# A change to a kernel

A Trainium2 kernel in raw Bass. Each change is traced through the code before it is run; then its result is given, and at the end why.

## The inputs

From the reference program:

~~~python
D_MODEL = 1024
BATCH = 1
SEQ = 256
DEPTH = 1
HEAD_DIM = 64
N_HEADS = D_MODEL // HEAD_DIM
N_HEADS_MOBA = N_HEADS // 2
N_HEADS_DIL = N_HEADS - N_HEADS_MOBA
MOBA_BLOCK = 256
MOBA_TOPK = 3
Q_BLOCK = 128
DILATED_BRANCHES = ((128, 1), (512, 4), (2048, 16))
D_FF = ((8 * D_MODEL // 3 + 255) // 256) * 256
ROPE_THETA = 10000.0
RMS_EPS = 1e-6
NEG_INF = -1e30
ATTN_SCALE = 1.0 / math.sqrt(HEAD_DIM)
kernel_name = "hybrid_moba_dilated_parallel_heads"
_drawn_inputs = setup_inputs
def setup_inputs(seed: int = 0) -> dict:
    key = jax.random.key(seed)
    ks = jax.random.split(key, 12)
    f32 = jnp.float32
    x = jax.random.normal(ks[0], (BATCH, SEQ, D_MODEL), f32)
    attn_norm = 1.0 + 0.02 * jax.random.normal(ks[1], (D_MODEL,), f32)
    w_in = jax.random.normal(ks[2], (D_MODEL, 3 * D_MODEL), f32) * D_MODEL ** -0.5
    moba_out_norm = 1.0 + 0.02 * jax.random.normal(ks[3], (N_HEADS_MOBA * HEAD_DIM,), f32)
    dil_out_norm = 1.0 + 0.02 * jax.random.normal(ks[4], (N_HEADS_DIL * HEAD_DIM,), f32)
    w_out = jax.random.normal(ks[5], (D_MODEL, D_MODEL), f32) * D_MODEL ** -0.5
    ffn_norm = 1.0 + 0.02 * jax.random.normal(ks[6], (D_MODEL,), f32)
    w_gate = jax.random.normal(ks[7], (D_MODEL, D_FF), f32) * D_MODEL ** -0.5
    w_up = jax.random.normal(ks[8], (D_MODEL, D_FF), f32) * D_MODEL ** -0.5
    w_down = jax.random.normal(ks[9], (D_FF, D_MODEL), f32) * D_FF ** -0.5
    final_norm = 1.0 + 0.02 * jax.random.normal(ks[10], (D_MODEL,), f32)
    return {"x": x, "attn_norm": attn_norm, "w_in": w_in,
            "moba_out_norm": moba_out_norm, "dil_out_norm": dil_out_norm,
            "w_out": w_out, "ffn_norm": ffn_norm, "w_gate": w_gate,
            "w_up": w_up, "w_down": w_down, "final_norm": final_norm}
def setup_inputs(seed=0):
    import zlib
    import numpy as np
    out = dict(_drawn_inputs(seed))
    spreads = {}
    factors = {'moba_out_norm': 5.565, 'dil_out_norm': 5.325, 'ffn_norm': 4.907, 'final_norm': 2.935}
    for name, (base, spread) in spreads.items():
        noise = np.random.default_rng([zlib.crc32(name.encode()), seed]).standard_normal(out[name].shape)
        drawn = base * np.exp(spread * noise) if base else spread * noise
        out[name] = __import__('jax').numpy.asarray(drawn.astype(out[name].dtype))
    for name, factor in factors.items():
        out[name] = (out[name] * factor).astype(out[name].dtype)
    return out
~~~

## The kernel

This version passes the check below. Parts that the changes do not touch are left out, as marked.

~~~python
import concourse.bass as bass
from concourse import mybir
from contextlib import ExitStack
SEQ, D_MODEL, HEAD_DIM, D_FF = 256, 1024, 64, 2816
EPS = 1e-6
MEAN_SCALE = D_MODEL ** -0.5
P = 128
SH = SEQ // P
KT = D_MODEL // P
NB = 512
GW = D_MODEL // 2
GH = GW // HEAD_DIM
HPAIRS = GH // 2
WARM = 8
SINGLES = KT
RING = 12
QUAD = 4
NQ = RING // QUAD
FC = 256
NCH = D_FF // FC
FT = FC // P
QKV_BLOCKS = 6 * KT
# ... lines 23 to 29 left out
OUT_BLOCKS = KT * D_MODEL // NB
GU_BLOCKS = KT
DOWN_BLOCKS = FT * D_MODEL // NB
STEP_BLOCKS = GU_BLOCKS + DOWN_BLOCKS
FFN0 = QKV_BLOCKS + OUT_BLOCKS
STEP1 = FFN0 + GU_BLOCKS
LAG_HI, LAG_LO = 2, 4
BLOCKS = FFN0 + NCH * STEP_BLOCKS
PAIRS = BLOCKS // 2
G_PAIRS = GU_BLOCKS // 2
STEP1_PAIR = STEP1 // 2
HR = STEP1 // RING
EARLY_HI = (RING + QUAD) // 2
TURN_BANK = (4, 5), (4, 6)
VALUE_BANK = 7, 6
SCORE_BANKS = (4, 5), (4, 5), (6, 7)
NH = NB // 2
SC_TILES = 6
RAW_B12, RAW_B11, RAW_B21, RAW_B22, RAW_P, RAW_Q, RAW_R, RAW_S = range(8)
# ... lines 49 to 58 stand in the diff
GU_BANK = 4
GU_FIRST = (4, 5), (6, 7)
COLUMNS = (0, 0), (0, 1), (1, 0), (1, 1), (0, 2), (1, 2)
QKV_AT = {gw: n for n, gw in enumerate(COLUMNS)}
SQUARES, LANDINGS = 3, 6
ROOM = (LANDINGS + SQUARES) * NB + 2 * D_MODEL
DRAW = ROOM - 8 * NB
SQ = 32
JS = P // SQ
# ... lines 68 to 168 left out
def build(nc, x, first, weights, final_norm, table, out):
# ... lines 170 to 172 left out
    with ctx:
        def sb(name, shape, dt=f32):
            return ctx.enter_context(nc.sbuf_tensor(name, shape, dt))
        def sem(name):
            return ctx.enter_context(nc.semaphore(name))
        front = sb("front", [P, FRONT_W])
        raw = sb("raw", [P, RING, NB])
        w_hi = sb("w_hi", [P, RING, NB], f32r)
        w_lo = sb("w_lo", [P, RING, NB], f32r)
# ... lines 182 to 185 left out
        h_hi = sb("h_hi", [P, 2, 8, P], f32r)
        h_lo = sb("h_lo", [P, 2, 8, P], f32r)
        xs = sb("xs", [P, SH, D_MODEL])
# ... lines 189 to 210 left out
        ssq = sb("ssq", [P, 10])
        ssq2 = sb("ssq2", [P, 10])
# ... lines 213 to 219 left out
        turned_sums = nc.dram_tensor("turned_sums", (2 * SH, SQ, P), f32, kind="Internal")
# ... lines 221 to 225 left out
        h_sums = room[:, 2 * NB:3 * NB].rearrange("p (x i b) -> p x i b", x=4, b=SQ)
        up = room[:, 3 * NB:4 * NB].rearrange("p (s f) -> p s f", s=SH)
        part_p1, part_u, part_w, part_v = probs[:, 1, :], probs[:, 2, :], probs[:, 3, :], room[:, 4 * NB:5 * NB]
        down_raw = room[:, DRAW:ROOM].rearrange("p (b n) -> p b n", n=NB)
        down_hi = o_hi[:].rearrange("p a s -> p (a s)").rearrange("p (b n) -> p b n", n=NB)
# ... lines 231 to 248 stand in the diff
            if c % 2 == 0:
                return tuple(w[:, QUAD + k:QUAD + k + n, :] for w in (w_hi, w_lo))
            if k < QUAD:
                return tuple(w[:, k:k + n, :] for w in (w_hi, w_lo))
            return tuple(w[:, k - QUAD:k - QUAD + n, :] for w in (more_hi, more_lo))
# ... lines 254 to 268 left out
        bank = [ctx.enter_context(nc.psum_tensor(f"bank{i}", [P, NB], f32)) for i in range(8)]
        placed = h_turned.rearrange("p i (x b) -> p x i b", b=SQ)
# ... lines 271 to 273 left out
        raw_full = [sem(f"raw_full{i}") for i in range(RING // 2)]
# ... lines 275 to 284 left out
        hi_ready = sem("hi_ready")
        lo_ready = sem("lo_ready")
# ... lines 287 to 322 left out
        res_done = sem("res_done")
        gu_done = sem("gu_done")
# ... lines 325 to 329 left out
        ht_hi = sem("ht_hi")
        ht_lo = sem("ht_lo")
# ... lines 332 to 334 left out
        in_down = sem("in_down")
        w_sum = sem("w_sum")
        down_hi_ready = sem("down_hi_ready")
        down_lo_ready = sem("down_lo_ready")
        down_done = sem("down_done")
        part_done = sem("part_done")
# ... lines 341 to 346 stand in the diff
        fin_ready = sem("fin_ready")
        fin_dve = sem("fin_dve")
        out_sent = sem("out_sent")
        RSTD_ORDER = ["attn", "o0", "o1", "ffn", "final"]
        rstd_count = {n: i + 1 for i, n in enumerate(RSTD_ORDER)}
        block = ctx.enter_context(nc.Block())
        def place(T, i):
            return landed[:, T % LANDINGS, i, :], p_squares[i * SQ:(i + 1) * SQ, T % SQUARES, :, :]
        @block.sync
        def _(sp):
            def pair(q, pos, h):
                first = 2 * h
                sp.dma_start(raw[:, pos * QUAD + first:pos * QUAD + first + 2, :].rearrange("p b n -> p (b n)"),
                             weights[bass.ds(q - FIRST_QUADS, 1), :, first * NB:(first + 2) * NB]
                             .rearrange("q p n -> (q p) n")).then_inc(raw_full[2 * pos + h], 16)
            word = 0
            for i, to in enumerate(first_dst):
                words = P * to.shape[1]
                sp.dma_start(to, first[word:word + words].rearrange("(p n) -> p n", p=P)).then_inc(in_first[i], 16)
# ... lines 366 to 369 left out
            for h in range(2):
                sp.wait_ge(lo_ready, h + 1)
                pair(NQ, 0, h)
            for s in range(SH):
                sp.dma_start(xs[:, s, :], x[0, s * P:(s + 1) * P, :]).then_inc(in_x[s], 16)
            for pos in range(1, NQ):
                for h in range(2):
                    sp.wait_ge(lo_ready, 2 * pos + h + 1)
# ... lines 378 to 464 left out
        def _(pe):
            def three_pass(dst, a_hi, a_lo, slot, first, last):
                return three_products(dst, a_hi, a_lo, w_hi[:, slot, :], w_lo[:, slot, :], first, last)
            def three_products(dst, a_hi, a_lo, w1, w2, first, last):
                pe.matmul(dst, a_hi, w1, start=first, stop=False)
                pe.matmul(dst, a_hi, w2, start=False, stop=False)
                return pe.matmul(dst, a_lo, w1, start=False, stop=last)
            def x_turn(j):
                dst = bank[4 + j]
# ... lines 474 to 479 left out
            def item(it):
# ... lines 481 to 495 left out
                elif kind == "score":
# ... lines 497 to 500 left out
                    done = (g * 3 + u) * 2
# ... lines 502 to 506 left out
                    for i in range(NB // keys):
                        for r in range(2):
                            head = attention_tile(2 * u + r)[1][i]
                            rows = slice(64 * r, 64 * r + 64)
                            dst = bank[SCORE_BANKS[u][r]][:, i * keys:(i + 1) * keys]
# ... lines 512 to 521 left out
                elif kind == "values":
# ... lines 523 to 534 left out
                    for i in range(NB // keys):
                        for b in range(kb):
                            for r in range(2):
                                T, head = g * SC_TILES + 2 * u + r, attention_tile(2 * u + r)[1][i]
                                x = i * kb + b
                                dst = bank[VALUE_BANK[half]][64 * r:64 * r + 64, head // 2 * P:(head // 2 + 1) * P]
# ... lines 541 to 572 left out
            def qkv_block(i):
# ... lines 574 to 585 left out
                for s in range(SH):
                    cols = slice(s * P, (s + 1) * P)
# ... lines 588 to 590 left out
            def out_block(i, s):
# ... lines 592 to 602 left out
                k, cols = g * 4 + kk, slice(s * P, (s + 1) * P)
# ... lines 604 to 619 left out
            def gate_up(c, k, s):
                cols = slice(s * P, (s + 1) * P)
                w1, w2 = gate_up_at(c, k, 1)
                dst = gate_up_bank(c, s)
                ins = three_products(dst[:], x_hi[:, k, cols], x_lo[:, k, cols], w1[:, 0, :], w2[:, 0, :],
                                     k == 0, k == KT - 1)
                if k == KT - 1:
                    ins.then_inc(gu_done, 1)
            def gate_up_half(c, s, h):
                for k in range(QUAD * h, QUAD * h + QUAD):
                    if s == 0 and k % 2 == 0:
                        pe.wait_ge(lo_ready, STEP1_PAIR + (c - 1) * G_PAIRS + k // 2 + 1)
                    gate_up(c, k, s)
# ... lines 633 to 639 stand in the diff
                    pe.wait_ge(down_lo_ready, parts_made(c, part))
# ... lines 641 to 646 stand in the diff
                if c == 0:
                    pe.wait_ge(evacuated, 4)
                hi, lo = second_forms_at(c)
# ... lines 650 to 655 stand in the diff
                pe.wait_ge(evacuated, 2 * NCH)
                for t in range(FT):
                    for s in range(SH):
                        ins = pe.transpose(bank[GU_BANK][:, (t * SH + s) * P:(t * SH + s + 1) * P],
# ... lines 660 to 700 stand in the diff
                        pe.wait_ge(lo_ready, FFN0 // 2 + k // 2 + 1)
                    pe.wait_ge(xt_lo, KT + k + 1)
                if k == 0 and s == 1:
# ... lines 704 to 706 left out
            for k in range(QUAD):
# ... lines 708 to 712 left out
            for s in range(SH):
                for k in range(QUAD, KT):
# ... lines 715 to 718 left out
            pe.wait_ge(res_done, 8)
            def step(c):
                pe.wait_ge(evacuated, 2 * c if c > 2 else 1)
# ... lines 722 to 731 stand in the diff
        @block.scalar
        def _(act):
            act.wait_ge(warm_ready, 1)
            act.activation(warm_out[:, 0:1], warm[:, 0:1], ACT.Exp)
            def ring_loads(p):
                return 16 * (p // (RING // 2) + (0 if p % (RING // 2) < SINGLES // 2 else 1))
            def split_hi(slot, pos, loads, done):
                act.wait_ge(raw_full[pos], loads)
                if done is not None:
                    act.wait_ge(blk_done, done)
                act.activation(w_hi[:, slot:slot + 2, :], raw[:, slot:slot + 2, :], ACT.Copy).then_inc(hi_ready, 1)
            def split_single(b):
                act.wait_ge(in_first[w_load[b]], 16)
                act.activation(w_hi[:, b, :], first_w[b], ACT.Copy).then_inc(hi_ready if b % 2 else hi_single, 1)
            def split_pair(p):
                split_hi(2 * p % RING, p % (RING // 2), ring_loads(p), 2 * p - 10 if p >= RING // 2 else None)
# ... lines 748 to 754 left out
            def sum_squares(src, width, dst, scale=1.0):
# ... lines 756 to 758 left out
                act.activation(junk[:, 0:width], src, ACT.Square, scale=scale,
                               accum_out=dst).then_inc(sq_done, 1)
# ... lines 761 to 783 left out
            def item(it):
# ... lines 785 to 798 left out
                elif kind == "turn":
# ... lines 800 to 803 left out
                    src = bank[TURN_BANK[qk_i][s]][:].rearrange("p (h s) -> p h s", h=HPAIRS)
                    scale = 1.0 if qk_i else HEAD_DIM ** -0.5
                    if s == 0:
                        act.activation(qkT_first[:, qk_i, :, :], src, ACT.Copy, scale=scale).then_inc(qk_first, 1)
                        act.wait_ge(qk_first, 2 * g + qk_i + 1)
                        src, scale = qkT_first[:, qk_i, :, :], 1.0
# ... lines 810 to 850 left out
            def gate_up_hi(c, j):
                p = STEP1_PAIR + (c - 1) * G_PAIRS + j
                act.wait_ge(raw_full[j], ring_loads(STEP1_PAIR + j) + 16 * (c - 1))
                if c == 1:
                    act.wait_ge(blk_done, FFN0)
                else:
                    act.wait_ge(gu_done, 2 * c - 2)
                act.activation(gate_up_at(c, 2 * j, 2)[0], raw[:, 2 * j:2 * j + 2, :], ACT.Copy).then_inc(hi_ready, 1)
            def evacuate(c, s):
                if c == 0 and s == 0:
                    act.wait_ge(rstd_ready, rstd_count["ffn"])
                    act.wait_ge(valued, SC_TILES)
                act.wait_ge(gu_done, 2 * c + s + 1)
                if c:
                    act.wait_ge(hid_ready, SH * (c - 1) + s + 1)
                src = gate_up_bank(c, s)
                act.activation(silu[:, s, :], src[:, 0:FC], ACT.Silu, scale=rstd[:, 6 + s:7 + s])
                act.activation(up[:, s, :], src[:, FC:2 * FC], ACT.Copy,
                               scale=rstd[:, 6 + s:7 + s]).then_inc(evacuated, 1)
            def hidden_hi(c):
# ... lines 871 to 878 stand in the diff
                               h_sums, ACT.Copy).then_inc(ht_hi, 1)
            def down_first_hi(c, part):
                if part:
                    act.wait_ge(w_sum, 3 * c + 1)
                else:
                    act.wait_ge(in_down, 16 * c + 16)
# ... lines 885 to 910 stand in the diff
                               ACT.Copy).then_inc(last_hi, 1)
            gate_up_hi(1, 1)
            item(("ffnturn", 2))
            item(("ffnturn", 3))
            gate_up_hi(1, 2)
            residual_squares(1)
            act.activation(warm_out[:, 1:2], warm[:, 0:1], ACT.Silu)
            gate_up_hi(1, 3)
            evacuate(0, 0)
            evacuate(0, 1)
            act.dma_start(gain_out, final_norm.partition_broadcast(P)).then_inc(in_gout, 16)
            gate_up_hi(2, 0)
            gate_up_hi(2, 1)
            down_first_hi(0, 0)
            gate_up_hi(2, 2)
            hidden_hi(0)
            gate_up_hi(2, 3)
            down_first_hi(0, 1)
            evacuate(1, 0)
            hidden_sums_hi(0)
            evacuate(1, 1)
            gate_up_hi(3, 0)
            gate_up_hi(3, 1)
            gate_up_hi(3, 2)
            evacuate(2, 0)
            hidden_hi(1)
            hidden_sums_hi(1)
            down_second_hi(0)
            gate_up_hi(3, 3)
            evacuate(2, 1)
            def step(c):
# ... lines 942 to 979 stand in the diff
                sum_squares(xs[:, s, cols], cols.stop - cols.start, dst[:, 8 + s:9 + s], MEAN_SCALE)
            def finish(n):
                act.wait_ge(rstd_ready, rstd_count["final"])
# ... lines 983 to 995 stand in the diff
            act.dma_start(out[0, P:2 * P, 0:NB], normed[:, 1, 0, :]).then_inc(out_sent, 16)
        @block.vector
        def _(dve):
            dve.memset(warm[:], 0.0).then_inc(warm_ready, 1)
            dve.memset(rsums[:], 1.0).then_inc(inverted, 1)
            def split_lo(slot, ready):
                dve.wait_ge(hi_ready, ready)
                dve.tensor_tensor(w_lo[:, slot:slot + 2, :], raw[:, slot:slot + 2, :],
                                  w_hi[:, slot:slot + 2, :].bitcast(f32), ALU.subtract).then_inc(lo_ready, 1)
            def split_pair(p):
                split_lo(2 * p % RING, p + 1)
            def ffn_turn(n):
                dve.wait_ge(xt_hi, KT - 1 + 2 * n + 2)
                for a in range(2):
                    k = 2 * n + a
                    dve.scalar_tensor_tensor(x_lo[:, k, :], bank[4 + n][:, a * SEQ:(a + 1) * SEQ],
                                             gain[:, G_FFN + k:G_FFN + k + 1], x_hi[:, k, :].bitcast(f32),
                                             ALU.mult, ALU.subtract).then_inc(xt_lo, 1)
            def first_lo(k):
# ... lines 1015 to 1017 left out
                dve.scalar_tensor_tensor(x_lo[:, k, :], first_x[k], gain[:, G_ATTN + k:G_ATTN + k + 1],
                                         x_hi[:, k, :].bitcast(f32), ALU.mult, ALU.subtract).then_inc(xt_lo, 1)
            dve.wait_ge(in_first[0], 16)
            dve.tensor_scalar(x_hi[:, 0, :], first_x[0], first_gain[:, G_ATTN:G_ATTN + 1], None, ALU.mult).then_inc(x0_hi, 1)
            for b in range(SINGLES):
                if QKV_ORDER[b][0] == 0:
                    first_lo(QKV_ORDER[b][1])
                dve.wait_ge(*((hi_ready, b // 2 + 1) if b % 2 else (hi_single, b // 2 + 1)))
# ... lines 1026 to 1029 left out
            def rotate(g, w, s):
                n = g * 4 + w * 2 + s
                j = QKV_AT[g, w]
                src = bank[2 * (j % 2) + s][:].rearrange("p (h d) -> p h d", h=GH)
# ... lines 1034 to 1053 left out
            def item(it):
# ... lines 1055 to 1063 left out
                elif kind == "turn":
                    _, g, qk_i, s = it
                    at = (slice(None), qk_i, slice(None), slice(s * P, (s + 1) * P))
# ... lines 1067 to 1119 left out
                elif kind == "olo":
                    _, g, s = it
                    dve.wait_ge(ot_hi, g * 2 + s + 1)
                    for k in range(KT // 2):
                        col = G_MIX + 4 * g + k
                        at = (slice(None), g * 4 + k, slice(s * P, (s + 1) * P))
# ... lines 1126 to 1128 left out
                elif kind == "residual":
                    g, n = it[1] // 2, it[1] % 2
                    dve.wait_ge(blk_done, QKV_BLOCKS + 8 * g + 4 * n + 4)
                    for s in range(SH):
# ... lines 1133 to 1135 left out
                        cols = xs[:, s, n * NB:(n + 1) * NB]
# ... lines 1137 to 1145 left out
            def gate_up_lo(c, j):
                dve.wait_ge(hi_ready, STEP1_PAIR + (c - 1) * G_PAIRS + j + 1)
                hi, lo = gate_up_at(c, 2 * j, 2)
                dve.tensor_tensor(lo, raw[:, 2 * j:2 * j + 2, :], hi.bitcast(f32), ALU.subtract).then_inc(lo_ready, 1)
            def multiply(c, s):
                dve.wait_ge(evacuated, 2 * c + s + 1)
                dve.tensor_tensor(hid[:, s, :], up[:, s, :], silu[:, s, :], ALU.mult).then_inc(hid_ready, 1)
            def turn_squares(c, s):
# ... lines 1154 to 1158 left out
                dve.transpose(turned_out[:, s, :, :],
                              hid[:, s, :].rearrange("p (x a) -> p x a", a=SQ)).then_inc(hid_turned, 1)
            def hidden_sums(c):
                dve.wait_ge(in_h, (c + 1) * 16 * JS)
                dve.tensor_tensor(h_sums[:, 0:2, :, :], placed[:, X_A21, :, :].unsqueeze(1).to_broadcast([P, 2, JS, SQ]),
                                  placed[:, X_A11:X_A22 + 1, :, :], ALU.subtract).then_inc(h_sum, 1)
                dve.wait_ge(h_sum, 3 * c + 1)
                dve.tensor_tensor(h_sums[:, H_F - H_G, :, :], placed[:, X_A11, :, :], h_sums[:, H_E - H_G, :, :],
                                  ALU.subtract).then_inc(h_sum, 1)
                dve.wait_ge(h_sum, 3 * c + 2)
                dve.tensor_tensor(h_sums[:, H_H - H_G, :, :], placed[:, X_A12, :, :], h_sums[:, H_F - H_G, :, :],
# ... lines 1170 to 1175 stand in the diff
                    hi, lo = (h[:, c % 2, x:x + n, :].rearrange("p x (i b) -> p x i b", b=SQ) for h in (h_hi, h_lo))
                    dve.tensor_tensor(lo, src, hi.bitcast(f32), ALU.subtract).then_inc(ht_lo, 1)
            def down_sums(c):
                dve.wait_ge(in_down, 16 * c + 16)
                if c:
                    dve.wait_ge(down_lo_ready, parts_made(c - 1, 2))
                dve.tensor_tensor(down_raw[:, RAW_P:RAW_Q + 1, :], down_raw[:, RAW_B11:RAW_B22 + 1:2, :],
                                  down_raw[:, RAW_B12, :].unsqueeze(1).to_broadcast([P, 2, NB]), ALU.add).then_inc(w_sum, 1)
                dve.wait_ge(w_sum, 3 * c + 1)
                dve.tensor_tensor(down_raw[:, RAW_R, :], down_raw[:, RAW_P, :], down_raw[:, RAW_B22, :],
                                  ALU.add).then_inc(w_sum, 1)
                dve.wait_ge(w_sum, 3 * c + 2)
                dve.tensor_tensor(down_raw[:, RAW_S, :], down_raw[:, RAW_R, :], down_raw[:, RAW_B21, :],
                                  ALU.add).then_inc(w_sum, 1)
            def down_first_lo(c, part):
                dve.wait_ge(down_hi_ready, parts_made(c, part))
                at, to = FORMS_A[2 * part], slice(2 * part, 2 * part + 2)
                dve.tensor_tensor(down_lo[:, to, :], down_raw[:, at:at + 2, :], down_hi[:, to, :].bitcast(f32),
                                  ALU.subtract).then_inc(down_lo_ready, 1)
            def down_second_lo(c):
                dve.wait_ge(down_hi_ready, parts_made(c, 2))
# ... lines 1197 to 1211 stand in the diff
                dve.tensor_tensor(lo, bank[GU_BANK][:], hi.bitcast(f32), ALU.subtract).then_inc(last_lo, 1)
            gate_up_lo(1, 0)
            item(("ffnturn", 2))
            item(("ffnturn", 3))
# ... lines 1216 to 1218 left out
            for s in range(SH):
                multiply(0, s)
# ... lines 1221 to 1223 left out
            down_sums(0)
            gate_up_lo(2, 2)
            down_first_lo(0, 0)
# ... lines 1227 to 1246 left out
            def step(c):
                if c == 3:
                    down_first_lo(1, 0)
                    down_first_lo(1, 1)
                gate_up_lo(c + 1, 0)
                if c > 3:
                    down_first_lo(c - 2, 0)
                    down_first_lo(c - 2, 1)
                gate_up_lo(c + 1, 1)
                hidden_sums(c - 1)
                gate_up_lo(c + 1, 2)
                multiply(c, 0)
                turn_squares(c, 0)
                hidden_lo(c - 1)
                gate_up_lo(c + 1, 3)
                down_second_lo(c - 2)
# ... lines 1263 to 1304 stand in the diff
                dve.wait_ge(res_done, done)
# ... lines 1306 to 1336 stand in the diff
        def _(pool):
            pool.memset(ones[:], 1.0).then_inc(consts_ready, 1)
            pool.memset(neg_half[:], -0.5).then_inc(consts_ready, 1)
            pool.wait_ge(consts_ready, 2)
# ... lines 1341 to 1347 left out
            def inverse_rms(cols, width, squares):
                pool.wait_ge(sq_done, squares)
                c = slice(*cols)
                link(pool.tensor_scalar(msq[:, c], ssq[:, c], 1.0 / width, EPS, ALU.mult, ALU.add))
                pool.tensor_tensor(rstd[:, c], msq[:, c], neg_half[:, c], ALU.pow).then_inc(rstd_ready, 1)
            def inverse_rms_of_parts(cols, first, second):
                c = slice(*cols)
                pool.wait_ge(sq_done, first)
# ... lines 1356 to 1360 left out
            def add_squares(n):
# ... lines 1362 to 1364 left out
                link(pool.tensor_tensor(o_halves, o_squares[:, 0:SEQ], o_squares[:, SEQ:GW], ALU.add))
                pool.tensor_tensor(o_sums[:, n % 2, :], o_halves[:, 0:P], o_halves[:, P:SEQ],
                                   ALU.add).then_inc(o_added, 1)
            def inverse_rms_of_o(g):
                c = slice(2 + 2 * g, 4 + 2 * g)
                pool.wait_ge(o_msq, g + 1)
                pool.tensor_tensor(rstd[:, c], msq[:, c], neg_half[:, c], ALU.pow).then_inc(rstd_ready, 1)
            for g in range(2):
                add_squares(2 * g)
                add_squares(2 * g + 1)
                inverse_rms_of_o(g)
            inverse_rms_of_parts((6, 8), 4, 6)
            c21, c12 = xs[:, 0, 0:NB], xs[:, 1, NB:2 * NB]
            pool.wait_ge(combined, 3)
            pool.tensor_tensor(c21, c21, part_w, ALU.subtract).then_inc(combined_pool, 1)
            pool.wait_ge(combined, 4)
            pool.tensor_tensor(c12, c12, part_v, ALU.add).then_inc(combined_pool, 1)
            inverse_rms_of_parts((8, 9), 7, 8)
            pool.wait_ge(ms_end, 2)
            pool.tensor_tensor(rstd[:, 9:10], ms[:, 1:2], neg_half[:, 9:10], ALU.pow).then_inc(rstd_ready, 1)
def kernel(**inputs):
    import numpy as np
    import concourse.bacc as bacc
# ... lines 1388 to 1390 left out
    table[:, C_KEYS:C_KEYS + P] = np.eye(P).reshape(P, SQ, JS).transpose(0, 2, 1).reshape(P, P)
# ... lines 1392 to 1425 left out
    def gate_up(c):
        cols = np.arange(c * FC, (c + 1) * FC)
        if c < NCH - 1:
            cols = cols.reshape(FT, SQ, JS).transpose(2, 0, 1).reshape(-1)
# ... lines 1430 to 1441 left out
    first = np.concatenate([np.concatenate([x_turned[k] for k in row_blocks] + [qkv[b] for b in blocks]
# ... lines 1443 to 1453 left out
~~~

## The check

Each version is built for the chip and then run in the instruction-level simulator with its race detector on. The run must end, and the outputs must be finite and agree with the reference within bounds. A version can fail by a data race, a semaphore race, a deadlock, NaN or inf, wrong values, a read of memory that it has not written, or a refusal by the build. The simulator fills memory that was never written with NaN and refuses most reads of bytes that still belong to an earlier tile.

## Change 1, to the kernel above

~~~diff
--- before.py
+++ after.py
@@ -49,10 +49,11 @@
 H_A11, H_A22, H_A12, H_G, H_E, H_F, H_H = range(7)
 X_A21, X_A11, X_A22, X_A12 = range(4)
 FORMS_A, FORMS_B = range(RAW_B11, RAW_P + 1), range(RAW_Q, RAW_S + 1)
-LAST_FORMED = NCH - 2
+LAST_FORMED = NCH - 3
+UNITS_AT = {(0, 0): X_A21, (0, 1): X_A22, (1, 0): X_A11, (1, 1): X_A12}
+BLOCK_AT = {(0, 0): RAW_B11, (0, 1): RAW_B12, (1, 0): RAW_B21, (1, 1): RAW_B22}
 def parts_made(c, part):
-    order = (0, 1, 2) if c < LAST_FORMED else (0, 2, 1)
-    return 3 * c + order.index(part) + 1
+    return 3 * c + part + 1
 PRODUCTS = {1: (H_A11, RAW_B11), 2: (H_A12, RAW_B21), 3: (H_H, RAW_B22), 4: (H_A22, RAW_S),
             5: (H_E, RAW_P), 6: (H_F, RAW_R), 7: (H_G, RAW_Q)}
 PRODUCT_BANK = {1: 0, 2: 1, 5: 2, 3: 3, 7: 6, 6: 7, 4: 5}
@@ -231,18 +232,8 @@
         down_lo = o_lo[:].rearrange("p a s -> p (a s)").rearrange("p (b n) -> p b n", n=NB)
         more_hi = qkT_hi[:].rearrange("p a h s -> p (a h s)").rearrange("p (b n) -> p b n", n=NB)
         more_lo = qkT_lo[:].rearrange("p a h s -> p (a h s)").rearrange("p (b n) -> p b n", n=NB)
-        def last_parts(j):
-            if j == 0:
-                return w_hi[:, 3, :], w_lo[:, 3, :]
-            if j == 1:
-                return more_hi[:, 3, :], more_lo[:, 3, :]
-            return w_hi[:, j + 2, :], w_lo[:, j + 2, :]
         def second_forms_at(c):
-            if c < LAST_FORMED - 1:
-                return down_hi, down_lo
-            if c < LAST_FORMED:
-                return w_hi[:, 0:QUAD, :], w_lo[:, 0:QUAD, :]
-            return more_hi, more_lo
+            return (down_hi, down_lo) if c < LAST_FORMED else (w_hi[:, 0:QUAD, :], w_lo[:, 0:QUAD, :])
         def gate_up_bank(c, s):
             return bank[GU_FIRST[c][s] if c < 2 else GU_BANK]
         def gate_up_at(c, k, n):
@@ -341,6 +332,7 @@
         p1_copied = sem("p1_copied")
         combined = sem("combined")
         combined_pool = sem("combined_pool")
+        nine_done = sem("nine_done")
         end_done = sem("end_done")
         ms_end = sem("ms_end")
         gained = sem("gained")
@@ -633,7 +625,7 @@
             def product(c, n, w1, w2):
                 h, _ = PRODUCTS[n]
                 return three_products(bank[PRODUCT_BANK[n]][:], h_hi[:, c % 2, h, :], h_lo[:, c % 2, h, :], w1, w2,
-                                      c == 0, c == NCH - 2 and n not in (2, 3, 4))
+                                      c == 0, c == LAST_FORMED and n in (1, 5, 6))
             def down_first(c):
                 pe.wait_ge(ht_lo, 2 * c + 2)
                 for part, order in enumerate(((1, 2), (5, 3))):
@@ -641,6 +633,8 @@
                     for n in order:
                         at = PRODUCTS[n][1] - FORMS_A[0]
                         ins = product(c, n, down_hi[:, at, :], down_lo[:, at, :])
+                        if c == LAST_FORMED and n in (1, 5):
+                            ins.then_inc(part_done, 1)
                 ins.then_inc(down_done, 1)
             def down_second(c):
                 pe.wait_ge(down_lo_ready, parts_made(c, 2))
@@ -650,6 +644,8 @@
                 for n in (7, 6, 4):
                     at = PRODUCTS[n][1] - FORMS_B[0]
                     ins = product(c, n, hi[:, at, :], lo[:, at, :])
+                    if c == LAST_FORMED and n in (7, 6):
+                        ins.then_inc(part_done, 1)
                 ins.then_inc(down_done, 1)
             def turn_last_hidden():
                 pe.wait_ge(hid_ready, SH * NCH)
@@ -660,41 +656,34 @@
                                            hid[:, s, t * P:(t + 1) * P], ident)
                 ins.then_inc(ht_pe, 1)
             def last_downs():
-                c = LAST_FORMED
-                pe.wait_ge(down_lo_ready, parts_made(c, 2))
-                pe.wait_ge(ht_lo, 2 * c + 2)
-                for n in (6, 7):
-                    at = PRODUCTS[n][1] - FORMS_B[0]
-                    product(c, n, more_hi[:, at, :], more_lo[:, at, :]).then_inc(part_done, 1)
-                pe.wait_ge(down_lo_ready, parts_made(c, 1))
-                for n in (1, 5):
-                    at = PRODUCTS[n][1] - FORMS_A[0]
-                    product(c, n, down_hi[:, at, :], down_lo[:, at, :]).then_inc(part_done, 1)
+                ends = {(0, 0): PRODUCT_BANK[4], (0, 1): PRODUCT_BANK[7], (1, 0): PRODUCT_BANK[2], (1, 1): PRODUCT_BANK[3]}
+                def plain(dst, h, x, hi, lo, j, cols, first, last):
+                    return three_products(dst[:, cols], h_hi[:, h, x, :], h_lo[:, h, x, :], hi[:, j, cols], lo[:, j, cols],
+                                          first, last)
+                whole, left, right = slice(0, NB), slice(0, NH), slice(NH, NB)
+                def ninth(s, n):
+                    for t in range(FT):
+                        ins = plain(bank[ends[s, n]], 1, UNITS_AT[s, t], more_hi, more_lo, BLOCK_AT[t, n], whole, False, False)
+                    return ins
+                def tenth(dst, s, n, cols, first=False):
+                    for t in range(FT):
+                        ins = plain(dst, 0, t * SH + s, down_hi, down_lo, 2 * t + n, cols, first and t == 0, t == FT - 1)
+                    ins.then_inc(end_done, 1)
+                pe.wait_ge(lo_ready, STEP1_PAIR + (NCH - 1) * G_PAIRS + 2)
+                pe.wait_ge(ht_lo, 2 * LAST_FORMED + 3)
+                ninth(0, 0)
+                pe.wait_ge(combined, 3)
+                ninth(0, 1)
                 turn_last_hidden()
-                for n in (2, 3):
-                    at = PRODUCTS[n][1] - FORMS_A[0]
-                    product(c, n, down_hi[:, at, :], down_lo[:, at, :])
-                at = PRODUCTS[4][1] - FORMS_B[0]
-                product(c, 4, more_hi[:, at, :], more_lo[:, at, :])
-                pe.wait_ge(lo_ready, STEP1_PAIR + (NCH - 1) * G_PAIRS + 3)
+                ninth(1, 0)
+                ninth(1, 1).then_inc(nine_done, 1)
+                pe.wait_ge(lo_ready, STEP1_PAIR + (NCH - 1) * G_PAIRS + 4)
                 pe.wait_ge(last_lo, 1)
-                def plain(dst, t, s, n, cols, first, last):
-                    x = t * SH + s
-                    return three_products(dst[:, cols], h_hi[:, 0, x, :], h_lo[:, 0, x, :],
-                                          *(part[:, cols] for part in last_parts(2 * t + n)), first, last)
-                whole = slice(0, NB)
-                for s, n, to in ((0, 0, PRODUCT_BANK[4]), (0, 1, GU_BANK), (1, 0, PRODUCT_BANK[2])):
-                    for t in range(FT):
-                        ins = plain(bank[to], t, s, n, whole, to == GU_BANK and t == 0, t == FT - 1)
-                    ins.then_inc(end_done, 1)
-                for t in range(FT):
-                    ins = plain(bank[PRODUCT_BANK[3]], t, 1, 1, slice(0, NH), False, t == FT - 1)
-                ins.then_inc(end_done, 1)
-                pe.wait_ge(p1_copied, 1)
-                pe.wait_ge(combined, 5)
-                for t in range(FT):
-                    ins = plain(bank[PRODUCT_BANK[1]], t, 1, 1, slice(NH, NB), t == 0, t == FT - 1)
-                ins.then_inc(end_done, 1)
+                tenth(bank[ends[0, 0]], 0, 0, whole)
+                tenth(bank[ends[0, 1]], 0, 1, whole)
+                tenth(bank[ends[1, 0]], 1, 0, whole)
+                tenth(bank[ends[1, 1]], 1, 1, left)
+                tenth(bank[PRODUCT_BANK[1]], 1, 1, right, True)
             def first_chunk(k, s):
                 if s == 0:
                     if k % 2 == 0:
@@ -722,10 +711,13 @@
                 for h in range(2):
                     gate_up_half(c, 0, h)
                 down_first(c - 2)
+                if c == NCH - 1:
+                    down_second(c - 2)
                 pe.wait_ge(evacuated, 2 * c + 1)
                 for h in range(2):
                     gate_up_half(c, 1, h)
-                down_second(c - 2)
+                if c < NCH - 1:
+                    down_second(c - 2)
             for c in range(2, NCH):
                 step(c)
             last_downs()
@@ -871,8 +863,9 @@
                 act.wait_ge(in_h, (c + 1) * 16 * JS)
                 if c >= 2:
                     act.wait_ge(down_done, 2 * c - 2)
-                act.activation(h_hi[:, c % 2, H_A11:H_A12 + 1, :].rearrange("p x (i b) -> p x i b", b=SQ),
-                               placed[:, X_A11:X_A12 + 1, :, :], ACT.Copy).then_inc(ht_hi, 1)
+                to, src = ((h_hi[:, c % 2, H_A11:H_A12 + 1, :], placed[:, X_A11:X_A12 + 1, :, :]) if c <= LAST_FORMED else
+                           (h_hi[:, c % 2, X_A21:X_A12 + 1, :], placed))
+                act.activation(to.rearrange("p x (i b) -> p x i b", b=SQ), src, ACT.Copy).then_inc(ht_hi, 1)
             def hidden_sums_hi(c):
                 act.wait_ge(h_sum, 3 * c + 3)
                 act.activation(h_hi[:, c % 2, H_G:H_H + 1, :].rearrange("p x (i b) -> p x i b", b=SQ),
@@ -885,26 +878,28 @@
                 if c == 0:
                     act.wait_ge(blk_done, FFN0)
                 else:
-                    act.wait_ge(down_done, 2 * c if c < LAST_FORMED else 2 * c - 1)
+                    act.wait_ge(down_done, 2 * c)
                 at = FORMS_A[2 * part]
                 act.activation(down_hi[:, 2 * part:2 * part + 2, :], down_raw[:, at:at + 2, :],
                                ACT.Copy).then_inc(down_hi_ready, 1)
             def down_second_hi(c):
                 act.wait_ge(w_sum, 3 * c + 3)
-                if c < LAST_FORMED - 1:
+                if c < LAST_FORMED:
                     act.wait_ge(down_done, 2 * c + 1)
                 else:
                     act.wait_ge(gu_done, 2 * NCH - 2)
                 act.activation(second_forms_at(c)[0][:, 0:len(FORMS_B), :], down_raw[:, FORMS_B[0]:FORMS_B[-1] + 1, :],
                                ACT.Copy).then_inc(down_hi_ready, 1)
+            def ninth_down_hi(j):
+                act.wait_ge(in_down, 16 * (NCH - 1))
+                act.wait_ge(gu_done, 2 * NCH - 2)
+                at = slice(2 * j, 2 * j + 2)
+                act.activation(more_hi[:, at, :], down_raw[:, at, :], ACT.Copy).then_inc(hi_ready, 1)
             def last_down_hi(j):
-                act.wait_ge(raw_full[G_PAIRS + j // 2], ring_loads(FFN0 // 2 + 2 + j // 2) + 16)
-                if j < 2:
-                    act.wait_ge(gu_done, 2 * NCH - 2)
-                    act.activation(last_parts(j)[0], raw[:, 8 + j, :], ACT.Copy).then_inc(hi_ready, 1)
-                else:
-                    act.wait_ge(gu_done, 2 * NCH)
-                    act.activation(w_hi[:, QUAD:QUAD + 2, :], raw[:, 10:12, :], ACT.Copy).then_inc(hi_ready, 1)
+                act.wait_ge(raw_full[G_PAIRS + j], ring_loads(FFN0 // 2 + 2 + j) + 16)
+                act.wait_ge(down_done, 2 * LAST_FORMED + 1)
+                act.activation(down_hi[:, 2 * j:2 * j + 2, :], raw[:, 8 + 2 * j:10 + 2 * j, :],
+                               ACT.Copy).then_inc(hi_ready, 1)
             def last_hidden_hi():
                 act.wait_ge(ht_pe, 1)
                 act.activation(h_hi[:, 0, 0:FT * SH, :].rearrange("p x b -> p (x b)"), bank[GU_BANK][:],
@@ -942,38 +937,34 @@
                 if c == 3:
                     down_first_hi(1, 0)
                     down_first_hi(1, 1)
-                if c < NCH - 1:
-                    gate_up_hi(c + 1, 0)
-                else:
-                    last_down_hi(0)
+                gate_up_hi(c + 1, 0)
                 if c > 3:
                     down_first_hi(c - 2, 0)
                     down_first_hi(c - 2, 1)
-                if c < NCH - 1:
-                    gate_up_hi(c + 1, 1)
-                else:
-                    down_second_hi(c - 2)
+                gate_up_hi(c + 1, 1)
                 hidden_hi(c - 1)
-                if c < NCH - 1:
-                    gate_up_hi(c + 1, 2)
-                else:
-                    last_down_hi(1)
+                gate_up_hi(c + 1, 2)
                 evacuate(c, 0)
                 hidden_sums_hi(c - 1)
-                if c < NCH - 1:
-                    gate_up_hi(c + 1, 3)
-                    down_second_hi(c - 2)
-                else:
-                    down_first_hi(c - 1, 0)
-                    down_second_hi(c - 1)
-                    down_first_hi(c - 1, 1)
+                gate_up_hi(c + 1, 3)
+                down_second_hi(c - 2)
                 evacuate(c, 1)
-                if c == NCH - 1:
-                    last_down_hi(2)
-            for c in range(3, NCH):
+            def last_step(c):
+                down_first_hi(c - 2, 0)
+                down_first_hi(c - 2, 1)
+                down_second_hi(c - 2)
+                hidden_hi(c - 1)
+                evacuate(c, 0)
+                act.wait_ge(part_done, 1)
+                act.activation(part_p1, bank[PRODUCT_BANK[1]][:], ACT.Copy).then_inc(p1_copied, 1)
+                ninth_down_hi(0)
+                ninth_down_hi(1)
+                last_down_hi(0)
+                last_down_hi(1)
+                evacuate(c, 1)
+            for c in range(3, NCH - 1):
                 step(c)
-            act.wait_ge(part_done, 3)
-            act.activation(part_p1, bank[PRODUCT_BANK[1]][:], ACT.Copy).then_inc(p1_copied, 1)
+            last_step(NCH - 1)
             last_hidden_hi()
             def end_squares(s, cols, dst, done):
                 act.wait_ge(res_done, done)
@@ -983,13 +974,13 @@
                 act.wait_ge(gained, n + 1)
                 act.activation(normed[:, 0, n, :], normed[:, 0, n, :], ACT.Copy,
                                scale=rstd[:, 8:9]).then_inc(fin_ready, 1)
-            end_squares(0, slice(0, NB), ssq, 9)
-            end_squares(0, slice(NB, 2 * NB), ssq2, 10)
+            end_squares(0, slice(0, NB), ssq, 10)
+            end_squares(0, slice(NB, 2 * NB), ssq2, 11)
+            end_squares(1, slice(0, NB), ssq, 12)
+            end_squares(1, slice(NB, NB + NH), ssq2, 13)
             finish(0)
-            end_squares(1, slice(0, NB), ssq, 11)
-            end_squares(1, slice(NB, NB + NH), ssq2, 12)
             finish(1)
-            act.wait_ge(gained, 3)
+            act.wait_ge(gained, 4)
             act.wait_ge(rstd_ready, rstd_count["final"] + 1)
             act.activation(normed[:, 1, 0, :], normed[:, 1, 0, :], ACT.Copy, scale=rstd[:, 9:10]).then_inc(fin_ready, 1)
             act.wait_ge(fin_ready, 3)
@@ -1170,6 +1161,10 @@
                                   ALU.subtract).then_inc(h_sum, 1)
             def hidden_lo(c):
                 dve.wait_ge(ht_hi, 2 * c + 1)
+                if c > LAST_FORMED:
+                    hi, lo = (h[:, c % 2, 0:len(UNITS_AT), :].rearrange("p x (i b) -> p x i b", b=SQ) for h in (h_hi, h_lo))
+                    dve.tensor_tensor(lo, placed, hi.bitcast(f32), ALU.subtract).then_inc(ht_lo, 1)
+                    return
                 for x, n, src in ((H_A11, 3, placed[:, X_A11:X_A12 + 1, :, :]), (H_G, 4, h_sums)):
                     if x:
                         dve.wait_ge(ht_hi, 2 * c + 2)
@@ -1197,15 +1192,16 @@
                 hi, lo = second_forms_at(c)
                 dve.tensor_tensor(lo[:, 0:len(FORMS_B), :], down_raw[:, FORMS_B[0]:FORMS_B[-1] + 1, :],
                                   hi[:, 0:len(FORMS_B), :].bitcast(f32), ALU.subtract).then_inc(down_lo_ready, 1)
+            def ninth_down_lo(j):
+                dve.wait_ge(hi_ready, STEP1_PAIR + (NCH - 1) * G_PAIRS + j + 1)
+                at = slice(2 * j, 2 * j + 2)
+                dve.tensor_tensor(more_lo[:, at, :], down_raw[:, at, :], more_hi[:, at, :].bitcast(f32),
+                                  ALU.subtract).then_inc(lo_ready, 1)
             def last_down_lo(j):
-                dve.wait_ge(hi_ready, STEP1_PAIR + (NCH - 1) * G_PAIRS + j + 1)
-                if j < 2:
-                    hi, lo = last_parts(j)
-                    dve.tensor_tensor(lo, raw[:, 8 + j, :], hi.bitcast(f32), ALU.subtract).then_inc(lo_ready, 1)
-                else:
-                    to = slice(QUAD, QUAD + 2)
-                    dve.tensor_tensor(w_lo[:, to, :], raw[:, 10:12, :], w_hi[:, to, :].bitcast(f32),
-                                      ALU.subtract).then_inc(lo_ready, 1)
+                dve.wait_ge(hi_ready, STEP1_PAIR + (NCH - 1) * G_PAIRS + 2 + j + 1)
+                at = slice(2 * j, 2 * j + 2)
+                dve.tensor_tensor(down_lo[:, at, :], raw[:, 8 + 2 * j:10 + 2 * j, :], down_hi[:, at, :].bitcast(f32),
+                                  ALU.subtract).then_inc(lo_ready, 1)
             def last_hidden_lo():
                 dve.wait_ge(last_hi, 1)
                 hi, lo = (h[:, 0, 0:FT * SH, :].rearrange("p x b -> p (x b)") for h in (h_hi, h_lo))
@@ -1263,42 +1259,35 @@
                 down_sums(c - 1)
                 multiply(c, 1)
                 turn_squares(c, 1)
+            p1, p5, p6, p7 = (bank[PRODUCT_BANK[n]][:] for n in (1, 5, 6, 7))
+            c11, c22 = xs[:, 1, 0:NB], xs[:, 0, NB:2 * NB]
             def last_step(c):
-                last_down_lo(0)
                 down_first_lo(c - 2, 0)
                 down_first_lo(c - 2, 1)
                 down_second_lo(c - 2)
-                hidden_sums(c - 1)
+                hidden_lo(c - 1)
+                multiply(c, 0)
+                dve.wait_ge(part_done, 1)
+                dve.tensor_tensor(c11, p1, c11, ALU.add).then_inc(combined, 1)
+                ninth_down_lo(0)
+                dve.wait_ge(part_done, 4)
+                dve.wait_ge(p1_copied, 1)
+                dve.tensor_tensor(part_u, p6, part_p1, ALU.subtract).then_inc(combined, 1)
+                dve.wait_ge(combined, 2)
+                dve.tensor_tensor(part_w, p7, part_u, ALU.add).then_inc(combined, 1)
+                dve.tensor_tensor(part_v, p5, part_u, ALU.add).then_inc(combined, 1)
+                ninth_down_lo(1)
+                dve.wait_ge(combined, 4)
+                dve.tensor_tensor(c22, c22, part_v, ALU.add).then_inc(combined, 1)
+                last_down_lo(0)
                 last_down_lo(1)
-                multiply(c, 0)
-                down_sums(c - 1)
-                hidden_lo(c - 1)
-                down_first_lo(c - 1, 0)
-                down_second_lo(c - 1)
-                down_first_lo(c - 1, 1)
                 multiply(c, 1)
             for c in range(3, NCH - 1):
                 step(c)
             last_step(NCH - 1)
-            last_down_lo(2)
-            p1, p5, p6, p7 = (bank[PRODUCT_BANK[n]][:] for n in (1, 5, 6, 7))
-            c11, c22 = xs[:, 1, 0:NB], xs[:, 0, NB:2 * NB]
-            dve.wait_ge(part_done, 2)
-            dve.tensor_tensor(c22, p7, c22, ALU.add).then_inc(combined, 1)
-            dve.wait_ge(p1_copied, 1)
-            dve.tensor_tensor(part_u, p6, part_p1, ALU.subtract).then_inc(combined, 1)
-            dve.wait_ge(combined, 2)
-            dve.tensor_tensor(part_w, p7, part_u, ALU.add).then_inc(combined, 1)
             last_hidden_lo()
-            dve.wait_ge(part_done, 4)
-            dve.tensor_tensor(part_v, p5, part_u, ALU.add).then_inc(combined, 1)
-            dve.tensor_tensor(c11, p1, c11, ALU.add).then_inc(combined, 1)
-            dve.wait_ge(combined, 4)
-            dve.tensor_tensor(c22, c22, part_v, ALU.add).then_inc(combined, 1)
-            dve.wait_ge(combined, 6)
-            def add_end(s, n, cols, done, src):
+            def add_end(s, n, cols, src):
                 at = slice(n * NB + cols.start, n * NB + cols.stop)
-                dve.wait_ge(end_done, done)
                 dve.tensor_tensor(xs[:, s, at], src[:, cols], xs[:, s, at], ALU.add).then_inc(res_done, 1)
             def with_gain(s, n, cols, done):
                 at = slice(n * NB + cols.start, n * NB + cols.stop)
@@ -1306,31 +1295,37 @@
                 dve.tensor_tensor(normed[:, s, n, cols], xs[:, s, at], gain_out[:, at], ALU.mult).then_inc(gained, 1)
             full, left, right = slice(0, NB), slice(0, NH), slice(NH, NB)
             dve.wait_ge(in_gout, 16)
-            dve.wait_ge(combined_pool, 1)
-            add_end(0, 0, full, 1, bank[PRODUCT_BANK[4]])
-            with_gain(0, 0, full, 9)
-            add_end(0, 1, full, 2, bank[GU_BANK])
-            with_gain(0, 1, full, 10)
-            add_end(1, 0, full, 3, bank[PRODUCT_BANK[2]])
-            with_gain(1, 0, full, 11)
             dve.wait_ge(combined_pool, 2)
-            add_end(1, 1, left, 4, bank[PRODUCT_BANK[3]])
-            add_end(1, 1, right, 4, bank[PRODUCT_BANK[3]])
-            with_gain(1, 1, left, 12)
+            dve.wait_ge(combined, 5)
+            dve.wait_ge(nine_done, 1)
+            add_end(1, 1, right, bank[PRODUCT_BANK[3]])
+            dve.wait_ge(end_done, 1)
+            add_end(0, 0, full, bank[PRODUCT_BANK[4]])
+            with_gain(0, 0, full, 10)
+            dve.wait_ge(end_done, 2)
+            add_end(0, 1, full, bank[PRODUCT_BANK[7]])
+            with_gain(0, 1, full, 11)
+            dve.wait_ge(end_done, 3)
+            add_end(1, 0, full, bank[PRODUCT_BANK[2]])
+            dve.wait_ge(end_done, 4)
+            add_end(1, 1, left, bank[PRODUCT_BANK[3]])
+            with_gain(1, 1, left, 13)
+            dve.wait_ge(res_done, 9)
+            dve.wait_ge(end_done, 5)
+            add_end(1, 1, right, bank[PRODUCT_BANK[1]])
             dve.wait_ge(sq_done, 10)
             dve.tensor_scalar(ms[:, 0:1], ssq[:, 9:10], ssq2[:, 9:10], EPS, ALU.add, ALU.add).then_inc(ms_end, 1)
-            dve.wait_ge(res_done, 13)
-            add_end(1, 1, right, 5, bank[PRODUCT_BANK[1]])
             last = xs[:, 1, NB + NH:2 * NB]
             dve.wait_ge(res_done, 14)
             dve.wait_ge(ms_end, 1)
             dve.tensor_tensor_reduce(out=normed[:, 1, 1, right], in0=last, in1=last, scale=1.0 / D_MODEL,
                                      scalar=ms[:, 0:1], op0=ALU.mult, op1=ALU.add,
                                      accum_out=ms[:, 1:2]).then_inc(ms_end, 1)
+            with_gain(1, 0, full, 12)
             dve.wait_ge(rstd_ready, rstd_count["final"] + 1)
             dve.scalar_tensor_tensor(normed[:, 1, 1, right], last, rstd[:, 9:10], gain_out[:, NB + NH:2 * NB],
                                      ALU.mult, ALU.mult).then_inc(fin_dve, 1)
-            dve.wait_ge(gained, 4)
+            dve.wait_ge(gained, 3)
             dve.tensor_scalar(normed[:, 1, 1, left], normed[:, 1, 1, left], rstd[:, 9:10], None,
                               ALU.mult).then_inc(fin_dve, 1)
         @block.gpsimd
~~~

### Trace

1. Hunks in order.
- `LAST_FORMED` 9 → 8 (NCH = 11); `UNITS_AT`, `BLOCK_AT` new; `parts_made` = 3c+part+1.
- `last_parts` removed; `second_forms_at(8)` gives `w_hi/w_lo[:, 0:4]`.
- New semaphore `nine_done`.
- PE: `part_done` now rises in `down_first`/`down_second` of chunk 8; `last_downs` runs chunk 9 plainly (`ninth`) and chunk 10 (`tenth`) into banks 5, 6, 1, 3, 0; in `step(10)`, `down_second(8)` moves before the s = 1 gate-up.
- ACT: `hidden_hi(9)` copies four units; `ninth_down_hi` writes `more_hi`; `last_down_hi` writes `down_hi`; new `last_step`; end counts shift.
- DVE: `hidden_lo(9)`, `ninth_down_lo`, `last_down_lo`; the combination moves into `last_step`; `p7 + c22` removed; end adds reordered.

2. Counts. FFN0 = 64, STEP1 = 72, STEP1_PAIR = 36, G_PAIRS = 4. After `gate_up_hi(10, 3)`, `hi_ready` = 36+9·4+4 = 76 = `STEP1_PAIR + (NCH - 1) * G_PAIRS`. ACT then adds `ninth_down_hi` 0, 1 (77, 78) and `last_down_hi` 0, 1 (79, 80). DVE waits 77, 78, 79, 80; PE waits `lo_ready` 78 and 80. `part_done` rises for products 1, 5, 7, 6, so 1 means P1 and 4 means all. `ht_lo` is 18 after chunk 8 and 19 after `hidden_lo(9)`; PE waits 2·8+3 = 19. `down_done` is 17 after `down_first(8)` and 18 after `down_second(8)`. Every count agrees.

3. Is there a cycle in step 10? `down_second(8)` needs `down_lo_ready` 27: ACT `down_second_hi(8)` needs `w_sum` 27 (`down_sums(8)`, DVE step 9) and `gu_done` 20 (PE step 9). PE then waits `evacuated` 21; `evacuate(10, 0)` needs `gu_done` 21, already given. DVE's `part_done` 4 comes from `down_second(8)`, which needs nothing later on DVE. `evacuate(10, 1)` needs `hid_ready` 20, from step 9. `turn_last_hidden` needs `hid_ready` 22 from `multiply(10, 1)`, whose predecessors need `hi_ready` 80 and `combined` 4, neither behind `ninth`. `hidden_hi(9)` needs `in_h` 160, which follows `turn_squares(9, 1)` in step 9; the DMA lines on SP are left out. The printed waits form no cycle.

4. `w_hi[:, 0:4]` as chunk 8's second forms. `gate_up_at` puts odd chunks, k < 4, there; chunk 9 is the last reader, finished at `gu_done` 20, which `down_second_hi(8)` waits. Chunk 10 is even and uses slots 4 to 11. `more_hi` held chunk 9, k ≥ 4; `ninth_down_hi` waits `gu_done` 20 and `in_down` 160, and `more_lo` follows through `hi_ready` 77. Closed by those waits.

5. `down_hi` overwritten by `last_down_hi`. Chunk 8 reads it only in `down_first(8)`; `act.wait_ge(down_done, 2 * LAST_FORMED + 1)` = 17 covers that, and `down_lo` follows through `hi_ready` 79. `down_first_hi(8)` waits `down_done` 16, after `down_second(7)`. The `raw_full[4 + j]` wait keeps the old value, 112, for the same slots 8 to 11.

6. `h_hi` slots. `hidden_hi(9)` writes slot 1 after `down_done` 16, the last read of chunk 7. `placed` has four x values, so shape [P, 4, 4, 32] matches `X_A21:X_A12 + 1`. `last_hidden_hi` writes slot 0 after `ht_pe`, given by a transpose that follows all chunk 8 products; matmuls complete in program order (the Trainium skill, TensorE: Matmul & The Clock Gate). No overlap remains.

7. Bank 6 is now a PE destination. `ninth(0, 1)` writes it after `pe.wait_ge(combined, 3)`. `combined` rises only on DVE: 1 `c11`, 2 `part_u`, 3 `part_w` (the last read of `p7`), 4 `part_v`, 5 `c22`. So the p7 read is complete. Bits: bank 6 last got `start` at c = 0, all columns were written since, so `first=False` accumulates onto P7. This replaces the removed `c22 += p7`: c22 = x + V + (P7 + chunks 9, 10). Pool waits 3 and 4 still mean `part_w` and `part_v`.

8. Bank 0. ACT copies P1 after `part_done` 1. DVE: `dve.wait_ge(part_done, 1)`, then `dve.tensor_tensor(c11, p1, c11, ALU.add)`. Both read bank 0, all partitions. Is either ordered after the other? `dve.wait_ge(p1_copied, 1)` stands later, before `part_u`. DVE's last waits before `part_done` 1 are `ht_hi` 19 and `evacuated` 21, both raised by ACT instructions ahead of the copy. ACT waits on nothing DVE raises after the add; `hi_ready` 77, which follows the copy, is waited only in `ninth_down_lo(0)`, after the add. In the old code `p1_copied` preceded the `c11` add. So two engines may read bank 0 together, both released by the same increment. The Trainium skill, PSUM — Partial Sum Buffer, states that two engines on one bank and quadrant collide, a ScalarE read with a VectorE read included. This is a bank conflict on the chip; it involves no write.

9. Later write to bank 0: `tenth(bank[0], 1, 1, right, True)` lost the waits `p1_copied` 1 and `combined` 5. PE has waited `combined` 3, which follows the `c11` add (1) and DVE's wait on `p1_copied`. Both readers are done.

10. Bank 3. After `nine_done`, DVE runs `add_end(1, 1, right, bank[3])`, reading columns 256 to 511, partitions 0 to 127. PE later runs `tenth(bank[ends[1, 1]], 1, 1, left)`, writing columns 0 to 255 of bank 3. Does PE wait for that read? After `nine_done` PE waits only `lo_ready` 80 and `last_lo` 1. On DVE `last_hidden_lo()` stands before `add_end`, and `last_down_lo(1)` earlier still. `res_done` 9 is waited by DVE alone. The read waits no `end_done`, so it is not ordered after the write either; it also sits behind `combined_pool` 2. In the old code both bank 3 reads waited `end_done` 4. A PE write and a DVE read of one bank are unordered, with only three `tenth` calls (18 matmuls) between them in time. The same PSUM page says disjoint columns of a bank still collide. The bytes themselves do not overlap.

11. Values of `ninth`. Old products give: row s = 1 uses A11 (bank 0, B11) and A12 (bank 1, B21); row s = 0 uses A21, A22. `UNITS_AT` matches: (1,0) A11, (1,1) A12, (0,0) A21, (0,1) A22. `BLOCK_AT` indices 1, 0, 2, 3 address `more_hi`, a straight copy of `down_raw[0:4]`. Whether the host stores chunk 9's blocks with signs or in this order lies in lines left out. No `down_sums(9)` runs, and slots 0 to 3 are only read.

12. End sequence. `res_done`: 9 right from bank 3, 10 (0,0), 11 (0,1), 12 (1,0), 13 left, 14 right from bank 0, guarded by `res_done` 9. ACT squares wait 10 to 13, correct. `gained`: 1, 2, 3 (left), 4 (1,0); ACT waits 4, DVE 3. `sq_done` 10 needs `res_done` 13 only, since both squares now precede `finish(0)`. `c11` gets bank 1 after `combined` 5. These close.

13. Weighing. Counts, waits and values in the printed lines agree. Two bank orderings were lost: bank 0, ACT read against DVE read (step 8), met first, and bank 3, PE write against DVE read (step 10). Both lack an edge on every schedule, though neither has a write overlapping read bytes, so detection depends on the detector tracking banks; the Trainium skill does not say. The check counts a PSUM bank conflict as a race, so a race report is the forecast, with a real chance of a pass.

Verdict before the run: it fails with a data race (chance of passing: 42 in 100).

### Result

The version failed with a data race.

~~~text
PsumBankConflict: PSUM bank conflict (core 0): DVE READ(bank0) and the earlier Activation READ(bank0) both use PSUM bank 0, partitions 0-31, and nothing orders them: the earlier instruction is Activation instruction #275 and engine DVE is only synchronized with Activation instructions through #274.
Prior Instruction I-2575 : ACT Activation wait:S[part_done]>=1 out=[dt.float32@probs_set+512:[[2048, 128], [1, 512]]] in=[dt.float32@bank0_set:[[512, 128], [1, 512]], 0, 1, 0] func=ActivationFunctionType.Copy  update:S[p1_copied]++1
Current Instruction I-3357 : DVE TensorTensor wait:S[part_done]>=1 out=[dt.float32@xs_set+1024:[[2048, 128], [1, 512]]] in=[dt.float32@bank0_set:[[512, 128], [1, 512]], dt.float32@xs_set+1024:[[2048, 128], [1, 512]]] op=AluOpType.add  update:S[combined]++1
~~~

## Trying a fix

Step 8 found it: I-2575 (ACT) and I-3357 (DVE, `c11`) both read bank 0 after `part_done` 1. The add needs `p1_copied` 1 first. Step 10's bank 3 slip is mended too: the left `tenth` needs `res_done` 9, the right half's read.

~~~diff
--- before.py
+++ after.py
@@ -683,4 +683,5 @@
                 tenth(bank[ends[0, 1]], 0, 1, whole)
                 tenth(bank[ends[1, 0]], 1, 0, whole)
+                pe.wait_ge(res_done, 9)
                 tenth(bank[ends[1, 1]], 1, 1, left)
                 tenth(bank[PRODUCT_BANK[1]], 1, 1, right, True)
@@ -1269,8 +1270,8 @@
                 multiply(c, 0)
                 dve.wait_ge(part_done, 1)
+                dve.wait_ge(p1_copied, 1)
                 dve.tensor_tensor(c11, p1, c11, ALU.add).then_inc(combined, 1)
                 ninth_down_lo(0)
                 dve.wait_ge(part_done, 4)
-                dve.wait_ge(p1_copied, 1)
                 dve.tensor_tensor(part_u, p6, part_p1, ALU.subtract).then_inc(combined, 1)
                 dve.wait_ge(combined, 2)
~~~

ACT's copy now precedes the `c11` add, and DVE's read of bank 3 precedes PE's left `tenth`. The copy waits on nothing DVE raises later, and `res_done` 9 depends on `nine_done`, `combined` and the pool, none behind a `tenth`, so no cycle appears. `res_done` stands at 8 beforehand. The remaining risk is a second race, likely in left-out buffer aliases such as `probs`, now written earlier, or in SP's waits. A pass is more likely than not. Chance of passing: 80 in 100.

The patched version stopped with an error in the simulator.

~~~text
RuntimeError: Attempt to read from psum tensor bank6 but that data is in the middle of an accumulation group. 
~~~

### A second try, on top of the first

The bank 0 report is gone; another fault that it hid now shows. The message names bank 6, read inside an accumulation group. `product` passes stop for chunk 8 only with `n in (1, 5, 6)`, so product 7's group is still open when DVE reads `p7` for `part_w`; `ninth(0, 1)` was to continue it. Bank 3 has the same slip: `ninth(1, 1)` never stops, yet `add_end(1, 1, right, ...)` reads it before the left `tenth` stops. A repair must close each group before its read. Stopping product 7, adding `p7` to `c22` and starting afresh in `ninth(0, 1)` avoids continuing a closed group. For bank 3 the right read returns behind `end_done` 4, as the passing kernel had it; `res_done` counts 9 to 13 are renumbered, and PE's wait is dropped.

~~~diff
--- before.py
+++ after.py
@@ -626,5 +626,5 @@
                 h, _ = PRODUCTS[n]
                 return three_products(bank[PRODUCT_BANK[n]][:], h_hi[:, c % 2, h, :], h_lo[:, c % 2, h, :], w1, w2,
-                                      c == 0, c == LAST_FORMED and n in (1, 5, 6))
+                                      c == 0, c == LAST_FORMED and n in (1, 5, 6, 7))
             def down_first(c):
                 pe.wait_ge(ht_lo, 2 * c + 2)
@@ -664,5 +664,6 @@
                 def ninth(s, n):
                     for t in range(FT):
-                        ins = plain(bank[ends[s, n]], 1, UNITS_AT[s, t], more_hi, more_lo, BLOCK_AT[t, n], whole, False, False)
+                        ins = plain(bank[ends[s, n]], 1, UNITS_AT[s, t], more_hi, more_lo, BLOCK_AT[t, n], whole,
+                                    (s, n) == (0, 1) and t == 0, False)
                     return ins
                 def tenth(dst, s, n, cols, first=False):
@@ -673,5 +674,5 @@
                 pe.wait_ge(ht_lo, 2 * LAST_FORMED + 3)
                 ninth(0, 0)
-                pe.wait_ge(combined, 3)
+                pe.wait_ge(combined, 5)
                 ninth(0, 1)
                 turn_last_hidden()
@@ -683,5 +684,4 @@
                 tenth(bank[ends[0, 1]], 0, 1, whole)
                 tenth(bank[ends[1, 0]], 1, 0, whole)
-                pe.wait_ge(res_done, 9)
                 tenth(bank[ends[1, 1]], 1, 1, left)
                 tenth(bank[PRODUCT_BANK[1]], 1, 1, right, True)
@@ -976,8 +976,8 @@
                 act.activation(normed[:, 0, n, :], normed[:, 0, n, :], ACT.Copy,
                                scale=rstd[:, 8:9]).then_inc(fin_ready, 1)
-            end_squares(0, slice(0, NB), ssq, 10)
-            end_squares(0, slice(NB, 2 * NB), ssq2, 11)
-            end_squares(1, slice(0, NB), ssq, 12)
-            end_squares(1, slice(NB, NB + NH), ssq2, 13)
+            end_squares(0, slice(0, NB), ssq, 9)
+            end_squares(0, slice(NB, 2 * NB), ssq2, 10)
+            end_squares(1, slice(0, NB), ssq, 11)
+            end_squares(1, slice(NB, NB + NH), ssq2, 12)
             finish(0)
             finish(1)
@@ -1278,6 +1278,7 @@
                 dve.tensor_tensor(part_w, p7, part_u, ALU.add).then_inc(combined, 1)
                 dve.tensor_tensor(part_v, p5, part_u, ALU.add).then_inc(combined, 1)
+                dve.tensor_tensor(c22, p7, c22, ALU.add).then_inc(combined, 1)
                 ninth_down_lo(1)
-                dve.wait_ge(combined, 4)
+                dve.wait_ge(combined, 5)
                 dve.tensor_tensor(c22, c22, part_v, ALU.add).then_inc(combined, 1)
                 last_down_lo(0)
@@ -1298,19 +1299,19 @@
             dve.wait_ge(in_gout, 16)
             dve.wait_ge(combined_pool, 2)
-            dve.wait_ge(combined, 5)
+            dve.wait_ge(combined, 6)
             dve.wait_ge(nine_done, 1)
-            add_end(1, 1, right, bank[PRODUCT_BANK[3]])
             dve.wait_ge(end_done, 1)
             add_end(0, 0, full, bank[PRODUCT_BANK[4]])
-            with_gain(0, 0, full, 10)
+            with_gain(0, 0, full, 9)
             dve.wait_ge(end_done, 2)
             add_end(0, 1, full, bank[PRODUCT_BANK[7]])
-            with_gain(0, 1, full, 11)
+            with_gain(0, 1, full, 10)
             dve.wait_ge(end_done, 3)
             add_end(1, 0, full, bank[PRODUCT_BANK[2]])
             dve.wait_ge(end_done, 4)
             add_end(1, 1, left, bank[PRODUCT_BANK[3]])
-            with_gain(1, 1, left, 13)
-            dve.wait_ge(res_done, 9)
+            add_end(1, 1, right, bank[PRODUCT_BANK[3]])
+            with_gain(1, 1, left, 12)
+            dve.wait_ge(res_done, 13)
             dve.wait_ge(end_done, 5)
             add_end(1, 1, right, bank[PRODUCT_BANK[1]])
@@ -1323,5 +1324,5 @@
                                      scalar=ms[:, 0:1], op0=ALU.mult, op1=ALU.add,
                                      accum_out=ms[:, 1:2]).then_inc(ms_end, 1)
-            with_gain(1, 0, full, 12)
+            with_gain(1, 0, full, 11)
             dve.wait_ge(rstd_ready, rstd_count["final"] + 1)
             dve.scalar_tensor_tensor(normed[:, 1, 1, right], last, rstd[:, 9:10], gain_out[:, NB + NH:2 * NB],
~~~

Product 7 is stopped before every read of `p7`, and bank 6 restarts only after `combined` 5, which follows those reads. Bank 3's right half is read after the left `tenth` has stopped the group, the form that passed before. Pool's counts 3 and 4 keep their meaning, and `c22` now ends at 6. No new wait depends on a later PE step. The risk left is a race or a value fault in left-out aliases or host ordering, so a pass is likely but not certain. Chance of passing: 80 in 100.

The patched version passed the check.

The pass confirms both cures in the simulator: bank 0's reads are ordered and bank 6's group is closed. It was not run on a chip. Bank 3's move was never tested alone. Given up are product 7 staying in bank 6 and the early read of bank 3's right half; the wait for `nine_done` is now redundant, since `end_done` 1, waited next, rises on a PE matmul issued after `ninth(1, 1)`. "A repair must close each group before its read" is too wide: that is how this repair met the simulator's check, and hardware allows a synchronised read inside a group.

## Why change 1 failed

The rule for bank 0 comes from the Trainium skill, PSUM — Partial Sum Buffer: two engines may not use one bank and quadrant at once, two reads included. In the original kernel `dve.wait_ge(p1_copied, 1)` stood ahead of the `c11` add and protected it. A chip would be harmed whenever the reads overlap: that page reports a collision error and mostly wrong data for colliding readers.

The second fault breaks a rule of the simulator: it refuses a read of data in the middle of an accumulation group. The old `product` stopped product 7 in its last formed chunk; the change left it open so that `ninth(0, 1)` could go on adding. By the same page a stop flag has no observable effect on the chip, and a synchronised read of a partial sum is allowed, so this second fault alone would not give wrong values there. The bank 3 read was different: besides its open group it was unordered against PE's left `tenth`, which the same collision rule forbids.

The trace in hindsight. Step 8 decided the first fault. Step 7 rightly found the `p7` read complete and the accumulation bits set, but no step asked whether product 7's group was stopped before the read, and that failed the second run. Step 3 gives the `in_h` wait of `hidden_hi(9)` as 160, but `(c + 1) * 16 * JS` with c = 9 and JS = 4 is 640; the slip does not bear on either fault. The doubt in step 13 is settled: the detector reports a read against a read. Step 10's pair on bank 3 was never reported by a run: the first run stopped before it, the second stopped at bank 6, and the patched version reads both halves only after `end_done` 4. Steps 3, 5 and 11 rested on left-out lines (the `in_h` loads, the `raw_full` loads, the host layout of chunk 9); the pass shows no fault there.

To carry over. When a change moves a ScalarE or VectorE read of a PSUM bank earlier, check that it is still ordered, before or after, against every read or write that another engine makes of the same bank and quadrant. Here a wait on the completion semaphore of ACT's read gave that order. Waiting on the same producer increment orders neither reader against the other, and two reads of one bank and quadrant collide. Check too that the bank's accumulation group is stopped before the read, since the simulator refuses one inside a group.
